# A change to a kernel

A Trainium2 kernel in raw Bass. Each change is traced through the code before it is run; then its result is given, and at the end why.

## The inputs

From the reference program:

~~~python
D_MODEL = 1024
BATCH = 1
SEQ = 256
DEPTH = 1
N_ATTN_HEADS = 8
SUB_HEAD_DIM = 64
V_HEAD_DIM = 2 * SUB_HEAD_DIM
ATTN_WIDTH = N_ATTN_HEADS * V_HEAD_DIM
ROPE_THETA = 10000.0
Q_BLOCK = 128
LAMBDA_BASE = 0.8
LAMBDA_AMP = 0.6
LAMBDA_RATE = 0.3
LRU_WIDTH = 1024
LRU_BLOCKS = 8
LRU_BLOCK_DIM = LRU_WIDTH // LRU_BLOCKS
CONV_WIDTH = 4
CONV_PAD_LEFT = (CONV_WIDTH - 1) // 2
CONV_PAD_RIGHT = CONV_WIDTH - 1 - CONV_PAD_LEFT
LRU_C = 8.0
N_DIRECTIONS = 2
N_GATED_BRANCHES = 2
PROJ_WIDTH = 3 * ATTN_WIDTH + 2 * LRU_WIDTH + N_GATED_BRANCHES * D_MODEL
SPLIT_POINTS = (ATTN_WIDTH, 2 * ATTN_WIDTH, 3 * ATTN_WIDTH,
                3 * ATTN_WIDTH + LRU_WIDTH, 3 * ATTN_WIDTH + 2 * LRU_WIDTH)
N_GROUPS = 4
EXPERTS_PER_GROUP = 4
N_EXPERTS = N_GROUPS * EXPERTS_PER_GROUP
TOP_K_IN_GROUP = 2
EXPERT_HIDDEN = 512
TOKEN_BLOCK = 128
RMS_EPS = 1e-6
DEPTH_2 = 2
HEAD_DIM = 64
N_HEADS = 4
BRANCH_WIDTH = N_HEADS * HEAD_DIM
N_BRANCHES = 4
MLA_Q_RANK = 192
MLA_V_DIM = 64
def setup_inputs(seed=0):
    out = dict(first_inputs(seed))
    for name, value in second_inputs(seed + 1).items():
        if name != "x":
            out[name + "_2"] = value
    return out
def setup_inputs(seed=0):
    import zlib
    import numpy as np
    out = dict(_drawn_inputs(seed))
    spreads = {}
    factors = {'q_norm_gain': 4.316,
     'k_norm_gain': 2.798,
     'lambda_k2': 5.161,
     'lru_ba': 8.0,
     'lru_bi': 5.261,
     'b_group_router': 4.428,
     'b_expert_router': 3.267,
     'mla_q_norm_2': 8.0,
     'mla_kv_norm_2': 8.0,
     'nsa_pos_2': 4.771,
     'nsa_b1_2': 8.0,
     'nsa_b2_2': 8.0,
     'b_merge_2': 8.0}
    for name, (base, spread) in spreads.items():
        noise = np.random.default_rng([zlib.crc32(name.encode()), seed]).standard_normal(out[name].shape)
        drawn = base * np.exp(spread * noise) if base else spread * noise
        out[name] = __import__('jax').numpy.asarray(drawn.astype(out[name].dtype))
    for name, factor in factors.items():
        out[name] = (out[name] * factor).astype(out[name].dtype)
    return out
~~~

## The kernel

This version passes the check below. Parts that the changes do not touch are left out, as marked.

~~~python
import math
from contextlib import ExitStack
import numpy as np
import concourse.bass as bass
from concourse import mybir
P = 128
SEQ = 256
NT = SEQ // P
D = 1024
NC = D // P
PROJ = 7168
HEADS = 8
# ... lines 13 to 32 left out
SLOT = 2048
# ... lines 34 to 48 left out
    at, table = 0, {}
# ... lines 50 to 69 left out
def two_blocks(nc, w, out, dbg=None):
# ... lines 71 to 73 left out
    with ctx:
# ... lines 75 to 78 left out
        RAW_SLOTS, SPLIT_SLOTS = 4, 2
        raw = sb("weights_raw", [P, RAW_SLOTS, SLOT])
        whi = sb("weights_high", [P, SPLIT_SLOTS, SLOT], f32r)
        wlo = sb("weights_low", [P, SPLIT_SLOTS, SLOT], f32r)
        act_hi = sb("act_high", [P, NC, SEQ], f32r)
        act_lo = sb("act_low", [P, NC, SEQ], f32r)
        mid_hi = sb("mid_high", [P, NC, SEQ], f32r)
        mid_lo = sb("mid_low", [P, NC, SEQ], f32r)
# ... lines 87 to 95 left out
        with ExitStack() as overlay:
# ... lines 97 to 99 left out
            whi_third, wlo_third = over("weights_high_third", SLOT), over("weights_low_third", SLOT)
# ... lines 101 to 129 left out
        raw_ready = [sem(f"raw_ready{s}") for s in range(RAW_SLOTS)]
        hi_ready = sem("hi_ready")
        lo_ready = sem("lo_ready")
        tile_used = sem("tile_used")
        branch_half = sem("branch_half")
# ... lines 135 to 218 left out
        def k_major(m, k0, c0, n=512):
            return m[k0:k0 + 512, c0:c0 + n].rearrange("(k p) n -> p k n", p=P)
# ... lines 221 to 235 left out
        T_MOE = len(tiles)
        tiles += [(None, 512)] * (6 * EXPERTS)
        T_LAYERS = len(tiles)
        tiles += [(None, 512)] * 12 + [(None, PROJ2 - 6 * 512)] * 2 + [(None, 512)] * 28
        def raw_tile(i, n=512):
            return raw[:, i % RAW_SLOTS, 0:4 * n]
        def in_third(i):
            return T_MOE <= i < T_LAYERS and (i - T_MOE) % 3 == 2
        def ring_slot(i):
# ... lines 245 to 274 stand in the diff
        xn = tm(11)
        def squares_act(act, half_ready):
            for half in range(2):
                half_ready(half)
                for t in range(NT):
                    cols = slice(512 * half, 512 * half + 512)
                    at = 2 * half + t
                    nc.scalar.activation(tm(5)[:, t, cols], x_tm[:, t, cols], ACT.Square, accum_out=n_ss[:, at:at + 1])\
# ... lines 283 to 286 left out
        def norm_act(act, k, half_ready):
            squares_act(act, half_ready)
            root_act(act, k)
            act.wait_ge(norm_rs, k + 1)
            nc.scalar.activation(xn[:, 0, :], x_tm[:, 0, :], ACT.Copy, scale=n_rs[:, 0:1]).then_inc(src_ready, 1)
# ... lines 292 to 311 left out
        def turn_act(act, k, hi, gain):
            for b in range(4):
                act.wait_ge(turned, k * 4 + b + 1)
                for cc in range(2):
                    last = nc.scalar.activation(hi[:, 2 * b + cc, :], bank(4 + b)[:, cc * SEQ:(cc + 1) * SEQ],
                                                ACT.Copy, scale=gain(2 * b + cc))
                last.then_inc(turned_hi, 1)
        def turn_dve(dve, k, hi, lo, gain, halfway=None):
            for b in range(4):
# ... lines 321 to 323 left out
                for cc in range(2):
                    c = 2 * b + cc
# ... lines 326 to 359 stand in the diff
        g_o = small(1)
# ... lines 361 to 373 left out
        def first_pe(pe):
            pe.wait_ge(par_in, 16)
            turn_pe(pe, 0, xn)
            for i in range(0, 8):
                if i < 2:
                    pe.wait_ge(turned_lo, 2 * i + 2)
                feature_tile(pe, i, i // 2, i % 2, act_hi, act_lo)
# ... lines 381 to 394 left out
            for i in range(20, 28):
                feature_tile(pe, i, i // 2, i % 2, act_hi, act_lo)
            pe.wait_ge(mid_lo_ready, 1)
            for i in range(28, 32):
                feature_tile(pe, i, i // 2, i % 2, mid_hi, mid_lo)
# ... lines 400 to 410 left out
            def scores(g):
# ... lines 412 to 416 left out
                for hh in range(2):
                    for c in range(2):
                        rows = slice(c * SUB, (c + 1) * SUB)
# ... lines 420 to 449 left out
            for i in range(32, 36):
                if i < 34:
                    pe.wait_ge(turned_lo, 4 + 2 * (i - 32) + 2)
                feature_tile(pe, i, i // 2, i % 2, act_hi, act_lo)
            for n, (j, h) in enumerate(OUT_ORDER):
                if j == 0:
                    pe.wait_ge(mid_lo_ready, 2 + h)
                token_tile(pe, T_OUT + n, T_OUT // 2 + j, h, mid_hi, mid_lo)
        def first_act(act):
# ... lines 459 to 462 left out
            act.wait_ge(par_in, 16)
# ... lines 464 to 470 stand in the diff
                        .then_inc(block_free[g % 2], 1)
# ... lines 472 to 474 left out
                elif g < 10:
# ... lines 476 to 479 left out
                    nc.scalar.activation(dst[:, :, n:n + 512], src.rearrange("p (t n) -> p t n", t=NT), ACT.Copy)\
# ... lines 481 to 489 left out
            def sigmoids(d):
                if d:
                    act.wait_ge(lru_scan, 1)
                for c in range(NC):
                    act.wait_ge(lru_mm, d * NC + c + 1)
                    for m, (dst, b) in enumerate(((r_fm, "ba"), (i_fm, "bi"))):
# ... lines 496 to 520 left out
            nc.scalar.activation(mid_hi[:, :, :], fm(5), ACT.Copy).then_inc(mid_hi_ready, 1)
# ... lines 522 to 552 left out
            for half in range(2):
                act.wait_ge(merged_ready, half + 1)
                cs4 = slice(4 * half, 4 * half + 4)
                nc.scalar.activation(mid_hi[:, cs4, :], merged[:, cs4, :], ACT.Copy).then_inc(mid_hi_ready, 1)
            for i in range(38, 41):
                high(act, i)
        def first_dve(dve):
# ... lines 560 to 746 left out
            for half in range(2):
                dve.wait_ge(mid_hi_ready, 2 + half)
                cs4 = slice(4 * half, 4 * half + 4)
                dve.tensor_tensor(mid_lo[:, cs4, :], merged[:, cs4, :], mid_hi[:, cs4, :].bitcast(f32), ALU.subtract)\
                    .then_inc(mid_lo_ready, 1)
            lows(2)
            add_block(dve, 18, T_OUT + 3, 0)
            lows(1)
# ... lines 755 to 761 stand in the diff
                block_read(dve, 12 + g % 2)
                dve.tensor_tensor(m, pair(g), slot(9)[:, n:n + 1024], ALU.mult).then_inc(block_free[g % 2], 1)
            else:
                t = slot(7)[:, n:n + 1024]
                dve.tensor_tensor(t, pair(g), slot(8)[:, n:n + 1024], ALU.mult).then_inc(block_free[g % 2], 1)
# ... lines 767 to 773 stand in the diff
        M0, B0 = T_MOE, T_MOE // 2
        logits = slot(0)[:, 0:40].rearrange("p (t n) -> p t n", t=NT)
        silu_g, hid = slot(2)[:, 0:1024], slot(2)[:, 1024:2048]
        silu_s, hid_s = silu_g[:, 0:HIDDEN], hid[:, 0:HIDDEN]
        router_wh, router_wl = mid_hi[:, 7, 0:NC * 20], mid_lo[:, 7, 0:NC * 20]
# ... lines 779 to 797 left out
        below, ones = mid_hi[:, 6, 0:P], mid_hi[:, 6, P:2 * P]
        sel_r = mid_lo[:, 6, 0:NT * EXPERTS].rearrange("p (t e) -> p t e", t=NT)
        rows_r = mid_lo[:, 6, 32:32 + 2 * NT * EXPERTS].rearrange("p (t r z) -> p t r z", t=NT, z=2)
        one_hots = [m[:, 4:6, :] for m in (mid_hi, mid_lo)]
        y_stage = [tm(11)[:, b, :] for b in range(2)]
        PAIRS = SPARSE // 2
        def gate_at(i):
            return M0 + 6 if i == 0 else M0 + 4 + 6 * i
        def up_at(i):
            return gate_at(i) + 2
        def down_at(i):
            return M0 + 14 + 6 * i if i < SPARSE - 1 else M0 + 78
        D_GATE = [M0, M0 + 76, M0 + 82, M0 + 88]
        D_UP = [M0 + 2, M0 + 80, M0 + 86, M0 + 92]
        D_DOWN = [M0 + 4, M0 + 84, M0 + 90, M0 + 94]
        DB_GATE = [B0, B0 + 4, B0 + 6, B0 + 10]
# ... lines 814 to 834 stand in the diff
                pe.wait_ge(one_hot, q + 1)
            if n == 0:
# ... lines 837 to 839 left out
            for f in range(2):
                fb = 2 * c + f
                for t in range(NT):
                    for z, part in enumerate((xn_hi, xn_lo)):
                        last = pe.matmul(bank(5 + n % 2)[:, f * SEQ:(f + 1) * SEQ], part[:, t, fb * P:(fb + 1) * P],
# ... lines 845 to 868 left out
        def item_down(pe, i):
            pe.wait_ge(s_lo, i + 1)
            for n in range(2):
# ... lines 872 to 875 left out
                item_tile(pe, down_at(i) + n, bank(2 + n), 0, mid_hi, mid_lo, slice(0, P), True, True)
        def moe_pe(pe):
            turn_pe(pe, 2, xn)
            pe.wait_ge(turned_lo, 10)
            feature_tile(pe, M0, B0, 0, act_hi, act_lo)
            pe.wait_ge(turned_lo, 12)
            pe.wait_ge(router_split, 2)
            for t in range(NT):
                for k in range(NC):
                    for q, (a, b) in enumerate(((act_hi, router_wh), (act_hi, router_wl), (act_lo, router_wh))):
# ... lines 886 to 900 left out
            for i in range(SPARSE):
                q, cols = i // 2, slice((i % 2) * P, (i % 2 + 1) * P)
# ... lines 903 to 909 left out
                item_tile(pe, gate_at(i), bank(0), 0, *picked[q % 2], cols, True, False)
# ... lines 911 to 914 left out
                item_tile(pe, gate_at(i) + 1, bank(0), 4, *picked[q % 2], cols, False, True)
# ... lines 916 to 919 left out
                item_tile(pe, up_at(i), bank(1), 0, *picked[q % 2], cols, True, False)
                if more:
                    gather_chunk(pe, q + 1, 2)
                item_tile(pe, up_at(i) + 1, bank(1), 4, *picked[q % 2], cols, False, True)
# ... lines 924 to 927 left out
            for d in range(1, DENSE + 1):
# ... lines 929 to 931 left out
                feature_tile(pe, D_GATE[d], DB_GATE[d], 0, act_hi, act_lo)
                if d == 1:
                    turn_hidden(pe, SPARSE - 1)
                feature_tile(pe, D_GATE[d] + 1, DB_GATE[d], 1, act_hi, act_lo)
# ... lines 936 to 938 left out
                else:
                    pe.wait_ge(hid_lo, d)
                    for n in range(2):
                        down_tile(pe, D_DOWN[d - 1] + n, DB_DOWN[d - 1] + n)
                for h in range(2):
                    feature_tile(pe, D_UP[d] + h, DB_UP[d], h, act_hi, act_lo)
            pe.wait_ge(hid_lo, DENSE + 1)
            for n in range(2):
                down_tile(pe, D_DOWN[DENSE] + n, DB_DOWN[DENSE] + n)
        def feed_moe(eng, convert, n):
            if M0 + n + 3 < T_LAYERS:
                convert(eng, M0 + n + 3)
            elif M0 + n + 3 == T_LAYERS:
# ... lines 952 to 958 stand in the diff
                act.wait_ge(hid_lo, d)
            nc.scalar.activation(silu_g, pair(g), ACT.Silu).then_inc(block_free[g % 2], 1)
        def dense_high(act, d):
            g = DB_UP[d]
            act.wait_ge(block_free[g % 2], g // 2 + 1)
            nc.scalar.activation(mid_hi[:, 0:4, :], hid.rearrange("p (k t) -> p k t", k=4), ACT.Copy)\
                .then_inc(hid_hi, 1)
        def pick_high(act, n):
            q, c = n // 4, n % 4
            act.wait_ge(gathered, n + 1)
            for f in range(2):
                last = nc.scalar.activation(picked[q % 2][0][:, 2 * c + f, :], bank(5 + n % 2)[:, f * SEQ:(f + 1) * SEQ],
# ... lines 971 to 988 stand in the diff
        def moe_act(act):
# ... lines 990 to 994 left out
            nc.scalar.activation(router_wh, prm("router_w"), ACT.Copy).then_inc(router_split, 1)
# ... lines 996 to 998 left out
            nc.scalar.activation(xn_hi, xn, ACT.Copy).then_inc(xn_split, 1)
# ... lines 1000 to 1017 left out
            for i in range(SPARSE):
                q, more = i // 2, i % 2 == 0 and i // 2 + 1 < PAIRS
                for n in range(6 if i else 4):
                    feed_moe(act, high, gate_at(i) - M0 + n)
# ... lines 1022 to 1029 left out
            for d in range(1, DENSE + 1):
                for n in range(6):
                    feed_moe(act, high, D_GATE[d] - M0 + n)
# ... lines 1033 to 1037 left out
                        item_out(act, SPARSE - 1, n - 2)
                    if n == 5:
# ... lines 1040 to 1046 stand in the diff
            dve.tensor_tensor(hid, pair(g), silu_g, ALU.mult).then_inc(block_free[g % 2], 1)
            dve.wait_ge(hid_hi, d + 1)
            dve.tensor_tensor(mid_lo[:, 0:4, :], hid.rearrange("p (k t) -> p k t", k=4),
# ... lines 1050 to 1056 stand in the diff
                c = cs[:, t * EXPERTS:t * EXPERTS + 1] if d == 0 else cs_rank[:, t, d - 1:d]
                last = dve.scalar_tensor_tensor(xs, pair(g)[:, t * 512:(t + 1) * 512], c, xs, ALU.mult, ALU.add)
            last.then_inc(block_free[g % 2], 1)
        def first_match(dve, own, values, best, out4):
# ... lines 1061 to 1063 left out
            own.done(dve.tensor_tensor(tie, tie, prm("first").unsqueeze(1).broadcast_to([P, NT, 4]), ALU.mult))
# ... lines 1065 to 1069 left out
        def route(dve, own, between):
# ... lines 1071 to 1078 left out
            dve.tensor_tensor(g_dif, gl, bc(g_max, [P, NT, 4]), ALU.subtract).then_inc(route_exp, 1)
# ... lines 1080 to 1096 left out
            dve.tensor_tensor(e_dif, m2, m1, ALU.subtract).then_inc(route_exp, 1)
# ... lines 1098 to 1177 left out
        def pick_low(dve, n):
            q, c = n // 4, n % 4
            dve.wait_ge(picked_hi, n + 1)
            for f in range(2):
                k = 2 * c + f
                last = dve.scalar_tensor_tensor(picked[q % 2][1][:, k, :], bank(5 + n % 2)[:, f * SEQ:(f + 1) * SEQ],
                                                G2(k), picked[q % 2][0][:, k, :].bitcast(f32), ALU.mult, ALU.subtract)
            last.then_inc(picked_lo, 1)
        def pair_places(dve, own, q):
# ... lines 1187 to 1190 left out
            two = sums.rearrange("p (j z) -> p j z", z=2)
            own.done(dve.scalar_tensor_tensor(at, two[:, :, 1], -4.0 * SEQ, two[:, :, 0], ALU.mult, ALU.add))
# ... lines 1193 to 1199 stand in the diff
            dve.tensor_tensor(hid_s, bank(1), silu_s, ALU.mult).then_inc(s_hid, 1)
        def item_low(dve, i):
            dve.wait_ge(s_hi, i + 1)
            dve.tensor_tensor(mid_lo[:, 0:4, 0:P], bank(4).rearrange("p (k t) -> p k t", k=4),
                              mid_hi[:, 0:4, 0:P].bitcast(f32), ALU.subtract).then_inc(s_lo, 1)
# ... lines 1205 to 1211 left out
        def moe_dve(dve, own):
            norm_dve(dve, 1)
            dve.wait_ge(router_split, 1)
            dve.tensor_tensor(router_wl, prm("router_w"), router_wh.bitcast(f32), ALU.subtract)\
# ... lines 1216 to 1222 left out
            dve.tensor_tensor(xn_lo, xn, xn_hi.bitcast(f32), ALU.subtract).then_inc(xn_split, 1)
# ... lines 1224 to 1243 left out
            for i in range(SPARSE):
                q, more = i // 2, i % 2 == 0 and i // 2 + 1 < PAIRS
                for n in range(6 if i else 4):
                    feed_moe(dve, low, gate_at(i) - M0 + n)
# ... lines 1248 to 1276 left out
        def moe_sp(sp):
# ... lines 1278 to 1287 left out
            sp.wait_ge(ordered, 1)
# ... lines 1289 to 1329 left out
        L_TILES, L_BLOCKS = 40, 26
        W_GATE, W_CMP, W_BRANCH, W_OUT = 14, 23, 32, 36
# ... lines 1332 to 1334 left out
        TB, BB = T_LAYERS, T_MOE // 2 + 16
        def gate_tile(n):
            return W_GATE + n if n < GATES_FIRST else W_CMP + 2 + n - GATES_FIRST
# ... lines 1338 to 1359 left out
        blk_hi, blk_lo = (m[:, 0:4, :].rearrange("p c t -> p (c t)") for m in (mid_hi, mid_lo))
# ... lines 1361 to 1384 left out
        def layer_pe(pe, l):
            r, rb = l * L_TILES, l * (L_BLOCKS // 2)
# ... lines 1387 to 1403 left out
            def prepare(kind):
                if kind in ("A", "D"):
                    q, kk, n = (AQ, AK, 0) if kind == "A" else (DQ, DK, 1)
                    if kind == "A":
                        pe.wait_ge(turned_lo, k * 4 + 4)
                        pe.wait_ge(block_free[BB % 2], BB // 2 + 1 + rb)
# ... lines 1410 to 1412 left out
                    for b, srcs in enumerate((heads(q)[0:2], heads(q)[2:4], heads(kk)[0:2], heads(kk)[2:4])):
                        last = turn_heads(4 + b, srcs, HD)
                    last.then_inc(prep_pe, 1)
                    if kind == "A":
                        for i in range(EARLY_A, W_GATE):
                            projection(i)
                        for g in (6, 7):
                            pe.wait_ge(block_free[(BB + g) % 2], (BB + g) // 2 + 1 + rb)
                    pe.wait_ge(prep_act, n + 1 + l * 13)
                    pe.wait_ge(prep_dve, n + 1 + l * 9)
                elif kind == "B":
# ... lines 1424 to 1426 left out
                    for t in range(NT):
                        cols = slice(t * P, (t + 1) * P)
                        pe.transpose(bank(4)[:, cols], stage[:, t, 0:P], ident)
                        pe.transpose(bank(4)[0:MQ - P, SEQ + t * P:SEQ + (t + 1) * P], stage[:, t, P:MQ], ident)
                        last = pe.transpose(bank(5)[:, cols], stage[:, t, MQ:MQ + MKV], ident)
# ... lines 1432 to 1436 left out
                    for t in range(NT):
                        cols = slice(t * P, (t + 1) * P)
                        pe.matmul(bank(6 + t)[:, 0:384], cT[:, 0, cols], uq[:, 0, :], start=True, stop=False)
                        pe.matmul(bank(6 + t)[:, 0:384], cT[0:MQ - P, 1, cols], uq[0:MQ - P, 1, :],
                                  start=False, stop=True)
                        last = pe.matmul(bank(4 + t), cT[:, 2, cols], ukv, start=True, stop=True)
# ... lines 1443 to 1447 left out
                    for b, srcs in enumerate((q[0:2], q[2:4], kk[0:2], kk[2:4])):
# ... lines 1449 to 1452 left out
                elif kind == "cmp":
# ... lines 1454 to 1461 left out
                    pe.wait_ge(prep_act, 10 + l * 13)
# ... lines 1463 to 1476 stand in the diff
                    pe.wait_ge(prep_act, 12 + l * 13)
# ... lines 1478 to 1491 left out
            for g, (kind, t) in enumerate(GROUPS_L):
# ... lines 1493 to 1527 left out
            for br in range(4):
                pe.wait_ge(turned_lo, k * 4 + 4 + br + 1)
# ... lines 1530 to 1544 stand in the diff
                token_tile(pe, TB + W_OUT + n, BB + B_LOUT + j, h, act_hi, act_lo, r, rb)
        def layer_act(act, l):
            own = Own(act, l_act_own, l * OWN_ACT)
            r, rb = l * L_TILES, l * (L_BLOCKS // 2)
            k = l * 2 + 3
            def feed(n):
                high(act, TB + n + 2, r)
            def feed_gate(n):
# ... lines 1553 to 1559 stand in the diff
                                                    ACT.Sigmoid, bias=lpar("bm", c, c + 1))
                    last.then_inc(block_free[g % 2], 1)
            high(act, TB, r)
            def half_of_x(half):
                if half:
                    high(act, TB + 1, r)
                act.wait_ge(block_free[half], (BB - 2) // 2 + 1 + rb)
# ... lines 1567 to 1569 left out
            def take_queries(kind, n, b=4):
                act.wait_ge(prep_pe, n + l * 8)
                w_ = rows_of(kind)
                return nc.scalar.activation(qTs[0:w_, :, :], bank(b, 2)[0:w_, :].rearrange("p (h t) -> p h t", h=4),
                                            ACT.Copy, scale=float(w_) ** -0.5)
            def silu(at):
                return nc.scalar.activation(proj[:, :, at:at + BW], proj[:, :, at:at + BW], ACT.Silu)
            for i in range(W_GATE):
# ... lines 1578 to 1580 left out
                if i == 10:
                    for g in (3, 4):
                        act.wait_ge(block_free[(BB + g) % 2], (BB + g) // 2 + 1 + rb)
                    for at in (AG, BG, CG):
                        silu(at)
                    nc.scalar.activation(proj[:, :, CGT:CGT + 12], proj[:, :, CGT:CGT + 12], ACT.Sigmoid)\
                        .then_inc(gates_ready, 1)
# ... lines 1588 to 1594 stand in the diff
            act.nop().then_inc(block_free[(BB + 7) % 2], 1)
            def prepare(kind):
                if kind == "D":
                    take_queries(kind, 2).then_inc(prep_act, 1)
                    g = BB + 6
                    act.wait_ge(block_free[g % 2], g // 2 + 1 + rb)
                    silu(DG).then_inc(gates_ready, 1)
                elif kind == "B":
                    act.wait_ge(l_turned, FIRST_ROUND[3] + l * NR)
                    for n, (at, w_) in enumerate(((BCQ, MQ), (BCKV, MKV))):
# ... lines 1605 to 1615 left out
                    nc.scalar.activation(cT[:, 0, :], bank(4)[:, 0:SEQ], ACT.Copy, scale=lpar("mqg", 0, 1))
                    nc.scalar.activation(cT[0:MQ - P, 1, :], bank(4)[0:MQ - P, SEQ:2 * SEQ], ACT.Copy,
                                         scale=lpar("mqg", 1, 2)[0:MQ - P])
                    nc.scalar.activation(cT[:, 2, :], bank(5)[:, 0:SEQ], ACT.Copy, scale=lpar("mkvg", 0, 1))\
# ... lines 1620 to 1622 left out
                    nc.scalar.activation(proj[:, :, 0:384], bank(6, 2).rearrange("p (t n) -> p t n", t=NT)[:, :, 0:384],
                                         ACT.Copy).then_inc(prep_act, 1)
                    kv = bank(4, 2).rearrange("p (t h n) -> p t h n", t=NT, h=4)
                    nc.scalar.activation(proj[:, :, 384:768].rearrange("p t (h n) -> p t h n", h=4)[:, :, :, 0:MN],
                                         kv[:, :, :, 0:MN], ACT.Copy)
                    nc.scalar.activation(y_tm[:, :, 512:768].rearrange("p t (h n) -> p t h n", h=4),
                                         kv[:, :, :, MN:MN + HD], ACT.Copy).then_inc(prep_act, 1)
                    feed_gate(5)
                    take_queries(kind, 5).then_inc(prep_act, 1)
                elif kind == "cmp":
                    take_queries(kind, 6, 5)
                    nc.scalar.activation(kTs[0:HD, 0:2, :], bank(7)[0:HD, :].rearrange("p (h t) -> p h t", h=2),
                                         ACT.Copy).then_inc(prep_act, 1)
                    act.wait_ge(prep_dve, 7 + l * 9)
# ... lines 1637 to 1643 stand in the diff
                    act.wait_ge(prep_pe, 7 + l * 8)
                    for v in range(2):
# ... lines 1646 to 1652 left out
            for g, (kind, t) in enumerate(GROUPS_L):
# ... lines 1654 to 1673 left out
                for rd in range(ROUNDS[g]):
# ... lines 1675 to 1678 left out
                    nc.scalar.activation(pTs[0:keys, :], bank(6)[0:keys, :], ACT.Copy).then_inc(l_copied, 1)
                feed_gate(FILLER[g])
            turn_act(act, k + 1, mid_hi, UNIT)
            for br in range(3):
                feed(W_BRANCH + br)
            for half in range(2):
                act.wait_ge(merged_ready, 2 * l + 3 + half)
                cs4 = slice(4 * half, 4 * half + 4)
                nc.scalar.activation(act_hi[:, cs4, :], fm(0)[:, cs4, :], ACT.Copy).then_inc(mid_hi_ready, 1)
                if half == 0:
                    feed(W_BRANCH + 3)
            for n in range(4):
                if n < 2:
                    feed(W_OUT + n)
            return own
        def layer_dve(dve, l):
            own = Own(dve, l_dve_own, l * OWN_DVE)
            r, rb = l * L_TILES, l * (L_BLOCKS // 2)
# ... lines 1697 to 1840 left out
            def output(g, kind, t, factor):
                br = {"A": 0, "B": 1, "cmp": 2, "slc": 2, "win": 2, "D": 3}[kind]
                y = y_tm[:, t, BW * br:BW * br + BW]
                y4 = y.rearrange("p (h n) -> p h n", h=4)
                gate = proj[:, t, (AG, BG, CG, DG)[br]:(AG, BG, CG, DG)[br] + BW]
# ... lines 1846 to 1856 left out
                else:
                    part = probs[g % 2][:, 0, :]
                    own.done(dve.tensor_tensor(part.rearrange("p (h n) -> p h n", h=4), o4,
                                               bc(factor, [P, 4, HD]), ALU.mult))
                    own.wait()
                    if kind == "slc":
                        dve.tensor_tensor(y, y, part, ALU.add).then_inc(l_out, 1)
                    else:
                        own.done(dve.tensor_tensor(y, y, part, ALU.add))
# ... lines 1866 to 1872 left out
            for g, (kind, t) in enumerate(GROUPS_L):
# ... lines 1874 to 1884 left out
                feed(gate_tile(FILLER[g]))
            dve.wait_ge(l_out, NG + l * NG)
            dve.nop().then_inc(src_ready, 2)
            turn_dve(dve, k + 1, mid_hi, mid_lo, UNIT)
            for half in range(2):
                g = BB + B_BRANCH - 2 + half
                dve.wait_ge(block_free[g % 2], g // 2 + 1 + rb)
            for br in range(4):
                for half in range(2):
                    g = BB + B_BRANCH + 2 * br + half
# ... lines 1895 to 1901 stand in the diff
                        dve.wait_ge(branch_added, 2 * (br - 2) + half + 1 + 4 * l)
                    dve.tensor_tensor(part if br else m, pair(g), gate, ALU.mult).then_inc(block_free[g % 2], 1)
                    if br == 3:
                        dve.wait_ge(block_free[g % 2], g // 2 + 1 + rb)
                        dve.tensor_tensor(m, m, part, ALU.add).then_inc(merged_ready, 1)
                if br < 3:
                    feed(W_BRANCH + br)
            for half in range(2):
                dve.wait_ge(mid_hi_ready, 2 * l + 4 + half)
                cs4 = slice(4 * half, 4 * half + 4)
                dve.tensor_tensor(act_lo[:, cs4, :], fm(0)[:, cs4, :], act_hi[:, cs4, :].bitcast(f32), ALU.subtract)\
                    .then_inc(mid_lo_ready, 1)
                if half == 0:
                    feed(W_BRANCH + 3)
            for n in range(2):
# ... lines 1917 to 1923 stand in the diff
            return own
        def merged_half(half):
            cols = slice(1024 * half, 1024 * half + 1024)
            return slot(0)[:, cols], slot(1)[:, cols]
        def layer_pool(pool, l):
            rb = l * (L_BLOCKS // 2)
            for br in (1, 2):
                for half in range(2):
                    g = BB + B_BRANCH + 2 * br + half
                    m, part = merged_half(half)
                    pool.wait_ge(block_free[g % 2], g // 2 + 1 + rb)
                    if br == 2:
                        pool.wait_ge(branch_added, half + 1 + 4 * l)
                    pool.tensor_tensor(m, m, part, ALU.add).then_inc(branch_added, 1)
        def layer_sp(sp, l):
# ... lines 1939 to 1941 left out
            def rows4(m, k0, c0, n=512):
                return m[:, k0:k0 + 512, c0:c0 + n].rearrange("o (k p) n -> p (o k) n", p=P), n
            for i in range(W_GATE):
                j = i // 2
                load_tile(sp, TB + i, r, rows4(one("w_in_2"), 512 * (i % 2), 512 * j, min(512, PROJ2 - 512 * j)))
            def merge(n):
                m = one("w_merge_2")[:, n // 4]
                load_tile(sp, TB + gate_tile(n), r, rows4(m, 512 * (n % 2), 512 * (n // 2 % 2)))
            for n in range(GATES_FIRST):
                merge(n)
            for half in range(2):
                src = one("nsa_w1")[:, :, SLOT * half:SLOT * half + SLOT].rearrange("o p (k n) -> p (o k) n", k=4)
                load_tile(sp, TB + W_CMP + half, r, (src, 512))
            for n in range(GATES_FIRST, 16):
                merge(n)
            for br in range(4):
                load_tile(sp, TB + W_BRANCH + br, r,
                          (one("w_branch_2")[:, br].rearrange("o (k p) n -> p (o k) n", p=P), 512))
            for n, (j, h) in enumerate(OUT_ORDER):
                load_tile(sp, TB + W_OUT + n, r, rows4(one("w_out_2"), 512 * h, 512 * j))
# ... lines 1962 to 1973 left out
        def last_sp(sp):
            for t in range(NT):
                sp.wait_ge(out_ready, t + 1)
                sp.dma_start(out[0][t * P:(t + 1) * P, :], xn[:, t, :]).then_inc(stored, 16)
            sp.wait_ge(stored, 16 * NT)
        @block.sync
        def _(sp):
            sp.dma_start(x_tm[:, :, :], w["x"][0].rearrange("(t p) d -> p t d", p=P)).then_inc(x_in, 16)
# ... lines 1982 to 2063 left out
def pack(inputs):
    cols = lambda a: np.ascontiguousarray(np.asarray(a).reshape(-1, P).T)
# ... lines 2066 to 2087 left out
def pack_layer(i, l):
    cols = lambda a: np.ascontiguousarray(np.asarray(a).reshape(-1, P).T)
# ... lines 2090 to 2111 left out
    arrays.update(params=pack(inputs), masks=masks(), cmp_masks=cmp_masks(),
                  final_gain=np.tile(np.asarray(inputs["final_norm_g_2"]).reshape(1, -1), (P, 1)))
# ... lines 2114 to 2119 left out
~~~

## The check

Each version is built for the chip and then run in the instruction-level simulator with its race detector on. The run must end, and the outputs must be finite and agree with the reference within bounds. A version can fail by a data race, a semaphore race, a deadlock, NaN or inf, wrong values, a read of memory that it has not written, or a refusal by the build. The simulator fills memory that was never written with NaN and refuses most reads of bytes that still belong to an earlier tile. The race detector takes semaphore waits and drains, with what follows from them, as order. Queue order serves between TensorE's matmuls and transposes, except in the row-tile case below; on another engine it does not order a compute instruction's write after an earlier compute instruction's read, whatever the distance. It also counts as data races, when nothing orders them, two engines on one PSUM bank and 32-partition quadrant, reads included; two matmuls from different row tiles of one tiling mode into one bank and quadrant; and two Pool instructions in which different Q7 cores both read or both write the same 16 partitions, the cores being counted from each operand's start partition. A wait on an engine's compute instruction covers its earlier compute instructions. Most reads of SBUF or PSUM bytes last written under another tensor's name are refused, padding included.

## Change 1, to the kernel above

~~~diff
--- before.py
+++ after.py
@@ -245,30 +245,42 @@
             return (i - T_MOE) % 3 if T_MOE <= i < T_LAYERS else i % SPLIT_SLOTS
         def ring_depth(i):
             return 3 if T_MOE + 2 <= i < T_LAYERS else SPLIT_SLOTS
-        def hi_tile(i, n=512):
-            return whi_third[:, 0:4 * n] if in_third(i) else whi[:, ring_slot(i), 0:4 * n]
-        def lo_tile(i, n=512):
-            return wlo_third[:, 0:4 * n] if in_third(i) else wlo[:, ring_slot(i), 0:4 * n]
+        def hi_tile(i):
+            return whi_third[:, :] if in_third(i) else whi[:, ring_slot(i), :]
+        def lo_tile(i):
+            return wlo_third[:, :] if in_third(i) else wlo[:, ring_slot(i), :]
+        def half_at(part, n):
+            return slice(1024 * part, 1024 * part + 2 * n)
+        def chunk_at(k, n):
+            at = 1024 * (k // 2) + k % 2 * n
+            return slice(at, at + n)
         def pair(g):
             return bank(2 * (g % 2), 2)
         block = ctx.enter_context(nc.Block())
+        def halves_of(n, r=0):
+            return 2 * n + r * 2
         def load_tile(sp, i, r=0, source=None):
             if i >= RAW_SLOTS:
-                sp.wait_ge(lo_ready, i - RAW_SLOTS + 1 + r)
+                sp.wait_ge(lo_ready, halves_of(i - RAW_SLOTS + 1, r))
             src, n = source or tiles[i]
             sp.dma_start(raw_tile(i, n).rearrange("p (k n) -> p k n", k=src.shape[1]), src)\
                 .then_inc(raw_ready[i % RAW_SLOTS], 16)
         def high(act, i, r=0):
             n = tiles[i][1]
             act.wait_ge(raw_ready[i % RAW_SLOTS], 16 * (i // RAW_SLOTS + 1) + r * (16 // RAW_SLOTS))
-            if i >= SPLIT_SLOTS:
-                act.wait_ge(tile_used, i - ring_depth(i) + 1 + r)
-            nc.scalar.activation(hi_tile(i, n), raw_tile(i, n), ACT.Copy).then_inc(hi_ready, 1)
+            for part in range(2):
+                cols = slice(2 * n * part, 2 * n * part + 2 * n)
+                if i >= SPLIT_SLOTS:
+                    act.wait_ge(tile_used, halves_of(i - ring_depth(i), r) + part + 1)
+                nc.scalar.activation(hi_tile(i)[:, half_at(part, n)], raw_tile(i, n)[:, cols], ACT.Copy)\
+                    .then_inc(hi_ready, 1)
         def low(dve, i, r=0):
             n = tiles[i][1]
-            dve.wait_ge(hi_ready, i + 1 + r)
-            dve.tensor_tensor(lo_tile(i, n), raw_tile(i, n), hi_tile(i, n).bitcast(f32), ALU.subtract)\
-                .then_inc(lo_ready, 1)
+            for part in range(2):
+                cols = slice(2 * n * part, 2 * n * part + 2 * n)
+                dve.wait_ge(hi_ready, halves_of(i, r) + part + 1)
+                dve.tensor_tensor(lo_tile(i)[:, half_at(part, n)], raw_tile(i, n)[:, cols],
+                                  hi_tile(i)[:, half_at(part, n)].bitcast(f32), ALU.subtract).then_inc(lo_ready, 1)
         def block_read(eng, g):
             eng.wait_ge(block_free[g % 2], g // 2 + 1)
         n_ss, n_ms, n_rt, n_rs = small(4), small(2), small(2), small(2)
@@ -326,34 +338,41 @@
                     last = dve.scalar_tensor_tensor(lo[:, c, :], bank(4 + b)[:, cc * SEQ:(cc + 1) * SEQ], gain(c),
                                                     hi[:, c, :].bitcast(f32), ALU.mult, ALU.subtract)
                 last.then_inc(turned_lo, 1)
-        def passes(a_hi, a_lo, i, n):
-            whole_hi, whole_lo = hi_tile(i, n), lo_tile(i, n)
+        def passes(a_hi, a_lo, i):
+            whole_hi, whole_lo = hi_tile(i), lo_tile(i)
             return ((a_hi, whole_hi), (a_hi, whole_lo), (a_lo, whole_hi))
-        def start_tile(pe, i, g, first, r=0, rb=0):
-            pe.wait_ge(lo_ready, i + 1 + r)
-            if first and g >= 2:
+        def half_ready(pe, i, k, r=0):
+            if k % 2 == 0:
+                pe.wait_ge(lo_ready, halves_of(i, r) + k // 2 + 1)
+        def half_used(last, k):
+            if k % 2:
+                last.then_inc(tile_used, 1)
+        def block_start(pe, g, rb=0):
+            if g >= 2:
                 pe.wait_ge(block_free[g % 2], g // 2 + rb)
         def token_tile(pe, i, g, h, a_hi, a_lo, r=0, rb=0, halves=2):
             n = tiles[i][1]
-            start_tile(pe, i, g, h == 0, r, rb)
+            if h == 0:
+                block_start(pe, g, rb)
             for k in range(4):
+                half_ready(pe, i, k, r)
                 for t in range(NT):
-                    for q, (a, b) in enumerate(passes(a_hi, a_lo, i, n)):
+                    for q, (a, b) in enumerate(passes(a_hi, a_lo, i)):
                         last = pe.matmul(pair(g)[:, t * 512:t * 512 + n], a[:, 4 * h + k, t * P:(t + 1) * P],
-                                         b[:, k * n:(k + 1) * n], start=(h == 0 and k == 0 and q == 0),
+                                         b[:, chunk_at(k, n)], start=(h == 0 and k == 0 and q == 0),
                                          stop=(h == halves - 1 and k == 3 and q == 2))
-            last.then_inc(tile_used, 1)
-        def feature_tile(pe, i, g, h, a_hi, a_lo, r=0, rb=0, s0=0, s1=4):
-            if s0 == 0:
-                start_tile(pe, i, g, h == 0, r, rb)
-            for s in range(s0, s1):
-                for k in range(4):
-                    for q, (a, b) in enumerate(passes(a_hi, a_lo, i, 512)):
+                half_used(last, k)
+        def feature_tile(pe, i, g, h, a_hi, a_lo, r=0, rb=0, k0=0, k1=4):
+            if h == 0 and k0 == 0:
+                block_start(pe, g, rb)
+            for k in range(k0, k1):
+                half_ready(pe, i, k, r)
+                for s in range(4):
+                    for q, (a, b) in enumerate(passes(a_hi, a_lo, i)):
                         last = pe.matmul(pair(g)[:, s * SEQ:(s + 1) * SEQ], b[:, k * 512 + s * P:k * 512 + (s + 1) * P],
                                          a[:, 4 * h + k, :], start=(h == 0 and k == 0 and q == 0 and s % 2 == 0),
                                          stop=(h == 1 and k == 3 and q == 2), skip_group_check=True)
-            if s1 == 4:
-                last.then_inc(tile_used, 1)
+                half_used(last, k)
         neg_lam, lam_s, lam_x = small(1), small(2), small(2)
         a_sum, a_rs, a_nb, a_c1 = small(8), small(4), small(4), small(2)
         ssq, rsq = small(64), small(64)
@@ -464,7 +483,7 @@
             turn_act(act, 0, act_hi, G1)
             high(act, 1)
             def read_block(g):
-                act.wait_ge(tile_used, 2 * g + 2)
+                act.wait_ge(tile_used, halves_of(2 * g + 2))
                 src = pair(g)
                 if g < 2:
                     nc.scalar.activation(slot(0)[:, g * 1024:(g + 1) * 1024], src, ACT.Copy)\
@@ -755,7 +774,7 @@
             add_block(dve, 19, T_OUT + 4, 1)
             return own
         def gate_product(dve, g):
-            dve.wait_ge(tile_used, 2 * g + 2)
+            dve.wait_ge(tile_used, halves_of(2 * g + 2))
             n = (g % 2) * 1024
             m = slot(5)[:, n:n + 1024]
             if g < 16:
@@ -767,7 +786,7 @@
                 block_read(dve, g)
                 dve.tensor_tensor(m, m, t, ALU.add).then_inc(merged_ready, 1)
         def add_block(dve, g, used, half):
-            dve.wait_ge(tile_used, used)
+            dve.wait_ge(tile_used, halves_of(used))
             xs = x_tm[:, :, 512 * half:512 * half + 512]
             dve.tensor_tensor(xs, xs, pair(g).rearrange("p (t n) -> p t n", t=NT), ALU.add)\
                 .then_inc(block_free[g % 2], 1)
@@ -814,21 +833,22 @@
         DB_UP = [B0 + 1, B0 + 5, B0 + 9, B0 + 13]
         DB_DOWN = [B0 + 2, B0 + 7, B0 + 11, B0 + 14]
         def down_tile(pe, i, g):
-            start_tile(pe, i, g, True)
+            block_start(pe, g)
             for k in range(4):
+                half_ready(pe, i, k)
                 for t in range(NT):
-                    for q, (a, b) in enumerate(passes(mid_hi, mid_lo, i, 512)):
+                    for q, (a, b) in enumerate(passes(mid_hi, mid_lo, i)):
                         last = pe.matmul(pair(g)[:, t * 512:(t + 1) * 512], a[:, k, t * P:(t + 1) * P],
                                          b[:, k * 512:(k + 1) * 512], start=(k == 0 and q == 0),
                                          stop=(k == 3 and q == 2))
-            last.then_inc(tile_used, 1)
+                half_used(last, k)
         def item_tile(pe, i, out, k0, a_hi, a_lo, cols, first, final):
-            pe.wait_ge(lo_ready, i + 1)
             for k in range(4):
-                for q, (a, b) in enumerate(passes(a_hi, a_lo, i, 512)):
+                half_ready(pe, i, k)
+                for q, (a, b) in enumerate(passes(a_hi, a_lo, i)):
                     last = pe.matmul(out, a[:, k0 + k, cols], b[:, k * 512:(k + 1) * 512],
                                      start=(first and k == 0 and q == 0), stop=(final and k == 3 and q == 2))
-            last.then_inc(tile_used, 1)
+                half_used(last, k)
         def gather_chunk(pe, q, c):
             n = 4 * q + c
             if c == 0:
@@ -952,7 +972,7 @@
                 pass
         def dense_silu(act, d):
             g = DB_GATE[d]
-            act.wait_ge(tile_used, D_GATE[d] + 2)
+            act.wait_ge(tile_used, halves_of(D_GATE[d] + 2))
             if d == 1:
                 act.wait_ge(s_hid, SPARSE)
             elif d:
@@ -971,18 +991,18 @@
                                             ACT.Copy, scale=G2(2 * c + f))
             last.then_inc(picked_hi, 1)
         def item_silu(act, i):
-            act.wait_ge(tile_used, gate_at(i) + 2)
+            act.wait_ge(tile_used, halves_of(gate_at(i) + 2))
             if i:
                 act.wait_ge(s_hid, i)
             nc.scalar.activation(silu_s, bank(0), ACT.Silu).then_inc(s_silu, 1)
         def item_high(act, i):
             act.wait_ge(s_turn, i + 1)
             if i:
-                act.wait_ge(tile_used, down_at(i - 1) + 2)
+                act.wait_ge(tile_used, halves_of(down_at(i - 1) + 2))
             nc.scalar.activation(mid_hi[:, 0:4, 0:P], bank(4).rearrange("p (k t) -> p k t", k=4), ACT.Copy)\
                 .then_inc(s_hi, 1)
         def item_out(act, i, n):
-            act.wait_ge(tile_used, down_at(i) + n + 1)
+            act.wait_ge(tile_used, halves_of(down_at(i) + n + 1))
             if i >= 2 and n == 0:
                 act.wait_ge(scattered[i % 2], 16 * (i // 2))
             nc.scalar.activation(y_stage[i % 2][:, 512 * n:512 * n + 512], bank(2 + n), ACT.Copy).then_inc(s_out, 1)
@@ -1040,7 +1060,7 @@
                         dense_high(act, d)
         def dense_hidden(dve, d):
             g, g_gate = DB_UP[d], DB_GATE[d]
-            dve.wait_ge(tile_used, D_UP[d] + 2)
+            dve.wait_ge(tile_used, halves_of(D_UP[d] + 2))
             dve.wait_ge(block_free[g_gate % 2], g_gate // 2 + 1)
             if d == 1:
                 dve.wait_ge(s_turn, SPARSE)
@@ -1050,7 +1070,7 @@
                               mid_hi[:, 0:4, :].bitcast(f32), ALU.subtract).then_inc(hid_lo, 1)
         def dense_add(dve, d, n, before):
             g = DB_DOWN[d] + n
-            dve.wait_ge(tile_used, D_DOWN[d] + n + 1)
+            dve.wait_ge(tile_used, halves_of(D_DOWN[d] + n + 1))
             dve.wait_ge(block_free[before % 2], before // 2 + 1)
             for t in range(NT):
                 xs = x_tm[:, t, 512 * n:512 * n + 512]
@@ -1193,7 +1213,7 @@
             own.wait()
             dve.tensor_scalar(place_i[:, 2 * q:2 * q + 2], at, 4.0 * SEQ, None, ALU.add).then_inc(placed, 1)
         def item_hidden(dve, i):
-            dve.wait_ge(tile_used, up_at(i) + 2)
+            dve.wait_ge(tile_used, halves_of(up_at(i) + 2))
             dve.wait_ge(s_silu, i + 1)
             if i:
                 dve.wait_ge(s_turn, i)
@@ -1463,14 +1483,16 @@
                     pe.wait_ge(prep_dve, 8 + l * 9)
                     for half in range(2):
                         i = TB + W_CMP + half
-                        pe.wait_ge(lo_ready, i + 1 + r)
                         for n in range(16):
+                            if n % 8 == 0:
+                                pe.wait_ge(lo_ready, halves_of(i, r) + n // 8 + 1)
                             pos = 16 * half + n
                             cols = slice(2 * NCP * pos, 2 * NCP * (pos + 1))
-                            for q, (a, b) in enumerate(passes(blk_hi, blk_lo, i, 512)):
+                            for q, (a, b) in enumerate(passes(blk_hi, blk_lo, i)):
                                 last = pe.matmul(bank(4)[0:2 * NCP, 0:CMP_HID], a[:, cols], b[:, n * P:(n + 1) * P],
                                                  start=(pos == 0 and q == 0), stop=(pos == 31 and q == 2))
-                        last.then_inc(tile_used, 1)
+                            if n % 8 == 7:
+                                last.then_inc(tile_used, 1)
                     filler(9)
                     pe.wait_ge(prep_act, 11 + l * 13)
                     pe.transpose(bank(5)[:, 0:P], hid_tm, ident).then_inc(prep_pe, 1)
@@ -1530,15 +1552,19 @@
                 i = TB + W_BRANCH + br
                 for half in range(2):
                     g = BB + B_BRANCH + 2 * br + half
-                    start_tile(pe, i, g, True, r, rb)
+                    block_start(pe, g, rb)
+                    pe.wait_ge(lo_ready, halves_of(i + 1, r))
                     for s in range(4):
                         at = half * 512 + s * P
                         for kc in range(2):
-                            for q, (a, b) in enumerate(passes(mid_hi, mid_lo, i, 512)):
+                            for q, (a, b) in enumerate(passes(mid_hi, mid_lo, i)):
                                 last = pe.matmul(pair(g)[:, s * SEQ:(s + 1) * SEQ], b[:, kc * D + at:kc * D + at + P],
                                                  a[:, 2 * br + kc, :], start=(kc == 0 and q == 0 and s % 2 == 0),
                                                  stop=(kc == 1 and q == 2), skip_group_check=True)
-                    last.then_inc(tile_used if half else branch_half, 1)
+                    if half:
+                        last.then_inc(tile_used, 2)
+                    else:
+                        last.then_inc(branch_half, 1)
             for n, (j, h) in enumerate(OUT_ORDER):
                 if j == 0:
                     pe.wait_ge(mid_lo_ready, 2 * l + 4 + h)
@@ -1553,7 +1579,7 @@
                 feed(gate_tile(n))
                 if n % 2:
                     g = BB + B_GATE + n // 2
-                    act.wait_ge(tile_used, TB + gate_tile(n) + 1 + r)
+                    act.wait_ge(tile_used, halves_of(TB + gate_tile(n) + 1, r))
                     for s in range(4):
                         c = 4 * (n // 2) + s
                         last = nc.scalar.activation(gates[:, c * SEQ:(c + 1) * SEQ], pair(g)[:, s * SEQ:(s + 1) * SEQ],
@@ -1588,7 +1614,7 @@
                 if i % 2:
                     g = i // 2
                     n = min(512, PROJ2 - 512 * g)
-                    act.wait_ge(tile_used, TB + i + 1 + r)
+                    act.wait_ge(tile_used, halves_of(TB + i + 1, r))
                     src = pair(BB + g).rearrange("p (t n) -> p t n", t=NT)[:, :, 0:n]
                     nc.scalar.activation(proj[:, :, 512 * g:512 * g + n], src, ACT.Copy)\
                         .then_inc(block_free[(BB + g) % 2], 1)
@@ -1637,7 +1663,7 @@
                     nc.scalar.activation(blk_hi, slot(11)[:, 1024:2048], ACT.Copy).then_inc(prep_act, 1)
                     feed_gate(8)
                     feed(W_CMP)
-                    act.wait_ge(tile_used, TB + W_CMP + 2 + r)
+                    act.wait_ge(tile_used, halves_of(TB + W_CMP + 2, r))
                     nc.scalar.activation(hid_tm[0:2 * NCP], bank(4)[0:2 * NCP, 0:CMP_HID], ACT.Copy)\
                         .then_inc(prep_act, 1)
                     feed(W_CMP + 1)
@@ -1895,7 +1921,7 @@
                     gate = gates[:, 2048 * br + 1024 * half:2048 * br + 1024 * half + 1024]
                     m, part = merged_half(half)
                     if half:
-                        dve.wait_ge(tile_used, TB + W_BRANCH + br + 1 + r)
+                        dve.wait_ge(tile_used, halves_of(TB + W_BRANCH + br + 1, r))
                     else:
                         dve.wait_ge(branch_half, br + 1 + 4 * l)
                     if br >= 2:
@@ -1917,7 +1943,7 @@
                 feed(W_OUT + n)
             for half in range(2):
                 g = BB + B_LOUT + half
-                dve.wait_ge(tile_used, TB + W_OUT + 3 + half + r)
+                dve.wait_ge(tile_used, halves_of(TB + W_OUT + 3 + half, r))
                 xs = x_tm[:, :, 512 * half:512 * half + 512]
                 dve.tensor_tensor(xs, xs, pair(g).rearrange("p (t n) -> p t n", t=NT), ALU.add)\
                     .then_inc(block_free[g % 2], 1)
~~~

### Trace

1. Hunks in order.
 - `hi_tile`, `lo_tile` return whole 2048-column slots; `half_at`, `chunk_at`, `halves_of` are new. `high`, `low` work per half on `lo_ready`, `hi_ready`, `tile_used`; `load_tile` only scales its `lo_ready` count.
 - `passes` loses `n`. `start_tile` becomes `half_ready`, `half_used`, `block_start`. `token_tile` waits and increments per half; `feature_tile` puts k outside s.
 - `read_block`, `gate_product`, `add_block`: `tile_used` counts go through `halves_of`.
 - `down_tile`, `item_tile`: per-half waits and increments.
 - `dense_silu`, `item_silu`, `item_high`, `item_out`, `dense_hidden`, `dense_add`, `item_hidden`: scaled counts.
 - The W_CMP loop signals at n = 7 and 15.
 - The branch loop waits for the whole tile and adds 2 at its end.
 - Layer gates, projection copies, `hid_tm`, branch merge and output add: scaled counts.

2. Do the counts balance? `high` gives two `hi_ready` per tile and `low` two `lo_ready`. On PE, `half_used` fires at k = 1 and k = 3, so two per tile. W_CMP fires at n = 7 and 15, again two. A branch tile gives 2 on its last matmul. So after tile i with layer offset r the value is 2(i+1)+2r, which is `halves_of(i + 1, r)`.
 - Tile 0: the PE waits for 1, then 2.
 - Tile 2: ACT waits `tile_used` >= 2·0+0+1 = 1, then 2, which are tile 0's halves.
 - Tile 136 in layer 1, r = 40: ACT waits 2·134+80+1 = 349. The tile used two places earlier than 136+40 is global tile 174, and 2·174+1 = 349. The counts agree.

3. Does the layout agree between writers and readers? For n = 512, `half_at(0)` is 0:1024 and `half_at(1)` is 1024:2048; `chunk_at` gives 0, 512, 1024, 1536, equal to the `k * 512` used by `feature_tile`, `down_tile` and `item_tile`. For the short tile, n = PROJ2 − 3072, the halves are 0:2n and 1024:1024+2n; chunks start at 0, n, 1024, 1024+n. Raw stays packed: `cols = slice(2 * n * part, ...)` reads chunks 2·part and 2·part+1 of the DMA's k-major layout. Only `token_tile` takes short tiles in the printed projection path (`pair(g)[:, t * 512:t * 512 + n]`), and it uses `chunk_at`. The gap 2n:1024 is never read. Branch tiles read `kc * D + at`, with D = 1024, so kc is the half; W_CMP with n < 8 stays below column 1024. Every read lies in a written half.

4. Can ACT overwrite a half still being read? `high(i)` part 0 writes columns 0:1024 of the slot after the first half of tile i − depth. In `feature_tile` with k outside s, k = 0 and 1 for all four s are finished when k = 1's last matmul increments. The Trainium skill says matmuls start and complete in program order, so that increment covers the earlier ones. The second half's matmuls read 1024:2048, disjoint bytes. Had s stayed outermost, the first half would be live until the end; the reordered loop closes this. In branch tiles s is outer and both halves live until half = 1 ends, and the 2 comes only there.

5. Ring changes at the borders. With `add_block(dve, 18, T_OUT + 3, 0)` and `T_OUT // 2 + j`, T_OUT = 36 and T_MOE = 40, T_LAYERS = 136. Tile 40, slot 0, depth 2: waits on tile 38, slot 0. Tile 42, third slot, depth 3: waits on 39, first half. Tile 43, slot 0, depth 3: tile 40. Tile 136, slot 0, waits 269 while the last occupant of slot 0 was 133, complete at 268. Tile 137, slot 1: occupant 134 is complete at 270, the wait is 271. Each border is covered.

6. Did other orders lean on the stronger waits? After `high(i)` part 1, ACT has waited for the whole of tile i − depth, as the old code did; DVE reaches the same through `hi_ready` part 1. On PE, the first half's `lo_ready` still covers all DVE work ahead of `low(i)` and, through `hi_ready`, all ACT work ahead of `high(i)`. Only the write of part 0 itself goes earlier. For tile 42 that write lands in overlaid bytes whose earlier users are in left-out lines; tile 39's remaining matmuls read `mid_hi`, `mid_lo` and the ring, so the half-tile of slack removes no visible order.

7. `wlo` and raw reuse. `low` part p waits for `hi_ready` of part p, which waited for PE's use of that half; PE used it only after `lo_ready`, so DVE's earlier read of `whi` is covered too. `load_tile` waits for `halves_of(i - RAW_SLOTS + 1, r)`: tile 4 waits for 2, both halves of tile 0, and each low half follows its high half. Raw is free by then.

8. PSUM bits under the new loop. Block columns s·256: s = 0, 1 in the first bank, s = 2, 3 in the second. At h = 0, k = 0, q = 0, s = 0 start clears the bank and writes; s = 1 finds clear bits and overwrites; s = 2 clears the second bank; s = 3 overwrites. From k = 1 on, all add. The skill's has_written rule gives the right sum, and no later start falls within the group.

9. Does `block_start` still guard the pair? It runs at h = 0, k0 = 0, `down_tile` start, and both branch halves, with the same `g // 2 + rb`. Item tiles never used it. Waiting for the block before `lo_ready` merely swaps two waits on PE, both formerly required at the same point, so no new cycle arises.

10. Deadlock by the split waits? PE at k = 2 needs `low(i)` part 1, which needs `high(i)` part 1, which needs the second half of tile i − 2 or i − 3, already issued earlier on PE. Nothing in this chain needs tile i to be finished.

11. Is `then_inc(tile_used, 2)` legal on a matmul? The programming rules speak of compute increments by 1, but as "can"; `dve.nop().then_inc(src_ready, 2)` shows the value accepted, though on a nop. A jump from 2j to 2j+2 satisfies both half waits from one engine, so no ambiguous meeting arises.

12. Names: `half_ready` is also a parameter of `squares_act` and `norm_act`; the parameter shadows the function there only. Callers of the `s0`, `s1` arguments are left out; if positional they now split by k, and `half_ready`/`half_used` act per k, so pieces still work. No printed line uses the removed names.

13. Weighing: all printed waits, layouts and bits close. The riskiest access is ACT's early write of half 0 of a slot while PE reads half 1; the k-outermost loop with `half_used(last, k)` closes it. Remaining doubt lies in left-out callers and waits and in the increment of 2. A pass is to be expected.

Verdict before the run: it passes the check (chance of passing: 86 in 100).

### Result

The version passed the check. It also gave the right result on a Trainium2 chip.

## Why change 1 passed

A near version failed with a data race:

~~~text
RaceCondition: Single-core race (core 0)
WRITE(weights_high) without proper synchronization with prior op READ(weights_high) which is DVE instruction #703, but this WRITE is only synchronized with DVE instructions through #702.
Prior Instruction I-9225 : DVE TensorTensor wait:S[hi_ready]>=R[DVE_tmp_9222] out=[dt.float32r@weights_low_set+984:[[4096, 128], [1, 984]]] in=[dt.float32@weights_raw_set+984:[[8192, 128], [1, 984]], dt.float32@weights_high_set+984:[[4096, 128], [1, 984]]] op=AluOpType.subtract  update:S[lo_ready]++1
[cut]
~~~

From that version to this one (the hunks that bear on the fault; 6 others are left out):

~~~diff
--- before.py
+++ after.py
@@ -246,8 +246,13 @@
         def ring_depth(i):
             return 3 if T_MOE + 2 <= i < T_LAYERS else SPLIT_SLOTS
-        def hi_tile(i, n=512):
-            return whi_third[:, 0:4 * n] if in_third(i) else whi[:, ring_slot(i), 0:4 * n]
-        def lo_tile(i, n=512):
-            return wlo_third[:, 0:4 * n] if in_third(i) else wlo[:, ring_slot(i), 0:4 * n]
+        def hi_tile(i):
+            return whi_third[:, :] if in_third(i) else whi[:, ring_slot(i), :]
+        def lo_tile(i):
+            return wlo_third[:, :] if in_third(i) else wlo[:, ring_slot(i), :]
+        def half_at(part, n):
+            return slice(1024 * part, 1024 * part + 2 * n)
+        def chunk_at(k, n):
+            at = 1024 * (k // 2) + k % 2 * n
+            return slice(at, at + n)
         def pair(g):
             return bank(2 * (g % 2), 2)
@@ -268,5 +273,6 @@
                 if i >= SPLIT_SLOTS:
                     act.wait_ge(tile_used, halves_of(i - ring_depth(i), r) + part + 1)
-                nc.scalar.activation(hi_tile(i, n)[:, cols], raw_tile(i, n)[:, cols], ACT.Copy).then_inc(hi_ready, 1)
+                nc.scalar.activation(hi_tile(i)[:, half_at(part, n)], raw_tile(i, n)[:, cols], ACT.Copy)\
+                    .then_inc(hi_ready, 1)
         def low(dve, i, r=0):
             n = tiles[i][1]
@@ -274,6 +280,6 @@
                 cols = slice(2 * n * part, 2 * n * part + 2 * n)
                 dve.wait_ge(hi_ready, halves_of(i, r) + part + 1)
-                dve.tensor_tensor(lo_tile(i, n)[:, cols], raw_tile(i, n)[:, cols], hi_tile(i, n)[:, cols].bitcast(f32),
-                                  ALU.subtract).then_inc(lo_ready, 1)
+                dve.tensor_tensor(lo_tile(i)[:, half_at(part, n)], raw_tile(i, n)[:, cols],
+                                  hi_tile(i)[:, half_at(part, n)].bitcast(f32), ALU.subtract).then_inc(lo_ready, 1)
         def block_read(eng, g):
             eng.wait_ge(block_free[g % 2], g // 2 + 1)
@@ -352,7 +358,7 @@
                 half_ready(pe, i, k, r)
                 for t in range(NT):
-                    for q, (a, b) in enumerate(passes(a_hi, a_lo, i, n)):
+                    for q, (a, b) in enumerate(passes(a_hi, a_lo, i)):
                         last = pe.matmul(pair(g)[:, t * 512:t * 512 + n], a[:, 4 * h + k, t * P:(t + 1) * P],
-                                         b[:, k * n:(k + 1) * n], start=(h == 0 and k == 0 and q == 0),
+                                         b[:, chunk_at(k, n)], start=(h == 0 and k == 0 and q == 0),
                                          stop=(h == halves - 1 and k == 3 and q == 2))
                 half_used(last, k)
~~~

The easiest place to break is a short projection tile followed in its ring slot by a full one. The message's `[1, 984]` at offset 984 gives 2n = 984, so n = 492.

The near version wrote both halves with packed `cols`: 0:984 and 984:1968. A later full tile's part 0 writes 0:1024, and `high` waits only for the short tile's first half (`halves_of(i - ring_depth(i), r) + part + 1`). That wait reaches back through the PE to `low` part 0, likely DVE #702. Part 1's subtract, #703, reads `weights_high` from 984, so columns 984:1024, 40 of them, are unordered. The message does not name the writer; likely it is ACT's `high` part 0 two tiles later. The PE's second-half matmuls would read those columns too (not run).

Here `half_at` starts part 1 at `1024 * part`, for every n. The short tile occupies 0:984 and 1024:2008, so the next 0:1024 write meets only the half it waited for, and `chunk_at` reads at the same places. The deciding rule, from the check and the message, is that a write needs an order with each earlier read, not with the engine's preceding instruction. The kernel before the change was safe because `high` waited for the whole tile.

The trace in hindsight. The forecast was right. Step 3 decided it: the short tile's halves stand at 0:2n and 1024:1024+2n, and steps 4 and 7 add that each half is rewritten only after its PE use, which itself followed `low`. With n = 492 that gives 0:984 and 1024:2008. The trace did not ask what a full tile does to a short tile's second half, and its closing step credited the k-outermost loop, which also matters but is not what the near version lacked. The run settles, for the simulator and the chip result given, the doubts on `then_inc(tile_used, 2)` in step 11, the unseen callers in step 12 and the left-out overlay users in step 6.

To carry over. When a whole-tile handshake is split into halves, check slots that hold tiles of different sizes in turn: each half must keep a fixed byte range, or the write of a larger tile's first half must wait for both halves of the smaller tile; with a wait for the first half alone it overwrites part of the smaller tile's second half.
